# A change to a kernel

A Trainium2 kernel in Tile. Each change is traced through the code before it is run; then its result is given, and at the end why.

## The inputs

From the reference program:

~~~python
D_MODEL = 2048
BATCH = 1
SEQ = 512
DEPTH = 1
D_MIX = D_MODEL
GLA_HEADS = 4
GLA_DK = 64
GLA_DV = 128
GLA_GATE_RANK = 16
GLA_GATE_NORMALIZER = 16.0
HGRN_HEADS = 4
HGRN_DK = 128
HGRN_DV = 128
MLA_HEADS = 8
MLA_Q_RANK = 512
MLA_KV_RANK = 512
MLA_NOPE = 128
MLA_ROPE = 64
MLA_DV = 128
ROPE_THETA = 10000.0
D_FF = -(-8 * D_MODEL // (3 * 256)) * 256
CHUNK = 64
Q_BLOCK = 128
EPS = 1e-6
IN_SIZES = (
    GLA_HEADS * GLA_DK,
    GLA_HEADS * GLA_DK,
    GLA_HEADS * GLA_DV,
    GLA_GATE_RANK,
    GLA_HEADS * GLA_DV,
    HGRN_HEADS * HGRN_DK,
    HGRN_HEADS * HGRN_DK,
    HGRN_HEADS * HGRN_DV,
    HGRN_HEADS * HGRN_DV,
    MLA_Q_RANK,
    MLA_KV_RANK,
    MLA_ROPE,
)
D_IN = sum(IN_SIZES)
kernel_name = "hybrid_gla_hgrn2_mla_sandwich_trunk"
_first_inputs = setup_inputs
_narrow_inputs = setup_inputs
~~~

The reference program's inputs, by name, type and shape:

~~~text
x: float32 [1, 512, 2048]
positions: int32 [1, 512]
attn_pre_norm: float32 [1, 2048]
w_in: float32 [1, 2048, 4688]
gla_gate_w2: float32 [1, 16, 256]
gla_gate_b: float32 [1, 256]
gla_out_norm: float32 [1, 128]
hgrn_lb_logits: float32 [1, 512]
hgrn_out_norm: float32 [1, 128]
mla_q_norm: float32 [1, 512]
mla_wq_b: float32 [1, 512, 1536]
mla_kv_norm: float32 [1, 512]
mla_wkv_b: float32 [1, 512, 2048]
mla_out_norm: float32 [1, 1024]
w_out: float32 [1, 2048, 2048]
attn_post_norm: float32 [1, 2048]
ffn_pre_norm: float32 [1, 2048]
w_gate: float32 [1, 2048, 5632]
w_up: float32 [1, 2048, 5632]
w_down: float32 [1, 5632, 2048]
ffn_post_norm: float32 [1, 2048]
~~~

## The kernel

This version passes the check below. Parts that the changes do not touch are left out, as marked.

~~~python
from contextlib import ExitStack
import numpy as np
import concourse.bass as bass
import concourse.tile as tile
from concourse import mybir
F32 = mybir.dt.float32
F32R = mybir.dt.float32r
I32 = mybir.dt.int32
U8 = mybir.dt.uint8
AF = mybir.ActivationFunctionType
ALU = mybir.AluOpType
PSUM = bass.MemoryType.PSUM
P = 128
S = 512
D = 2048
KT = D // P
DFF = 5632
FT = DFF // P
EPS = 1e-6
NTT = S // P
# ... lines 21 to 26 stand in the diff
LEVELS = (64, 32, 16, 8, 4, 2, 1)
O_GQ, O_GK, O_GV, O_GLOW, O_GOUT = 0, 256, 512, 1024, 1040
O_HQ, O_HF, O_HI, O_HOUT = 1552, 2064, 2576, 3088
O_QC, O_KVC, O_KPE = 3600, 4112, 4624
C_PRE, C_POST, C_FFN = 0, 16, 32
C_MQ, C_MKV, C_MO = 48, 52, 56
C_GO, C_HO, C_LB, C_GB = 64, 65, 66, 70
C_INVF, C_SGN = 72, 73
NCC = 74
TWO_PI = 2.0 * np.pi
M23 = float(1.5 * 2 ** 23)
M34 = float(1.5 * 2 ** 34)
def _bits12(v):
    m, e = np.frexp(v)
    return float(np.ldexp(np.floor(m * 4096.0), e - 12))
CW1 = _bits12(TWO_PI)
CW2 = _bits12(TWO_PI - CW1)
CW3 = float(np.float32(TWO_PI - CW1 - CW2))
class Net:
# ... lines 46 to 51 left out
    def nm(self, s):
        self.uid += 1
        return f"{s}{self.uid}"
    def u(self, dt=F32):
        return self.U.tile([P, 512], dt, tag="u", name=self.nm("u"))
    def mx(self, dt=F32):
        return self.M.tile([P, 512], dt, tag="m", name=self.nm("m"))
    def sm(self, n=4, dt=F32):
        return self.C.tile([P, 8], dt, tag="small", name=self.nm("sm"), bufs=24)[:, :n]
    def acc(self):
        return self.PA.tile([P, 512], F32, tag="acc", name=self.nm("acc"))
    def aux(self):
        return self.PX.tile([P, 512], F32, tag="aux", name=self.nm("aux"))
    def hp(self, off=40000):
        return self.tc.high_priority(off)
    def wsplit(self, src, n=1024, pool=0):
        nc = self.nc
        with self.hp():
            st = self.R.tile([P, 1024], F32, tag="ws", name=self.nm("ws"), bufs=NWS)[:, :n]
            nc.sync.dma_start(st, src)
            h = self.R.tile([P, 1024], F32R, tag="wh", name=self.nm("wh"), bufs=NWH)[:, :n]
            nc.scalar.activation(h, st, AF.Copy)
            lo = self.R.tile([P, 1024], F32R, tag="wl", name=self.nm("wl"), bufs=NWL)[:, :n]
            d = n - pool
            nc.vector.tensor_tensor(lo[:, :d], st[:, :d], h[:, :d], op=ALU.subtract)
            if pool:
                nc.gpsimd.tensor_tensor(lo[:, d:], st[:, d:], h[:, d:], op=ALU.subtract)
        return h, lo
    def mm3(self, ps, ah, al, bh, bl, start, stop):
        mm = self.nc.tensor.matmul
        mm(ps, lhsT=ah, rhs=bh, start=start, stop=False)
        mm(ps, lhsT=ah, rhs=bl, start=False, stop=False)
        mm(ps, lhsT=al, rhs=bh, start=False, stop=stop)
    def split(self, src, hi=None, lo=None, alloc=None):
        alloc = alloc or self.u
        hi = alloc(F32R) if hi is None else hi
        lo = alloc(F32R) if lo is None else lo
        self.nc.scalar.activation(hi, src, AF.Copy)
        self.nc.vector.tensor_tensor(lo, src, hi, op=ALU.subtract)
        return hi, lo
    def gemm_fm(self, w, blk, xs, evac, ps=None):
        nk = len(xs)
        ps = ps or [self.acc(), self.acc()]
        for kc in range(nk // 4):
            wh, wl = self.wsplit(w[blk, kc])
            for k4 in range(4):
                k = kc * 4 + k4
                xh, xl = xs[k]
                for c in range(2):
                    sl = slice(k4 * 256 + c * P, k4 * 256 + (c + 1) * P)
# ... lines 102 to 105 left out
    def gemm_tm(self, w, blk, xs, evac):
        nk = len(xs)
        ps = [self.acc() for _ in range(NTT)]
        for kc in range(nk // 2):
            wh, wl = self.wsplit(w[blk, kc])
            for k2 in range(2):
                k = kc * 2 + k2
                xh, xl = xs[k]
                ws = slice(k2 * 512, (k2 + 1) * 512)
                for tt in range(NTT):
                    ts = slice(tt * P, (tt + 1) * P)
# ... lines 117 to 121 left out
    def rstd(self, ss, n, cols, eng=None):
        nc = self.nc
        eng = eng or nc.vector
        v = self.sm(cols)
        nc.vector.tensor_scalar(v, ss, 1.0 / n, EPS, op0=ALU.mult, op1=ALU.add)
        ii = self.sm(cols, I32)
        nc.vector.tensor_scalar(ii, v.bitcast(I32), 1, None, op0=ALU.logical_shift_right)
        y = self.sm(cols)
        nc.vector.tensor_scalar(y.bitcast(I32), ii, -1.0, 1597463007.0,
                                op0=ALU.mult, op1=ALU.add)
        w = self.sm(cols)
        eng.tensor_scalar(v, v, -0.5, None, op0=ALU.mult)
        for _ in range(3):
            eng.tensor_tensor(w, y, y, op=ALU.mult)
            eng.tensor_tensor(w, w, v, op=ALU.mult)
            if eng is nc.vector:
                eng.scalar_tensor_tensor(y, w, 1.5, y, op0=ALU.add, op1=ALU.mult)
            else:
                eng.tensor_scalar(w, w, 1.5, None, op0=ALU.add)
                eng.tensor_tensor(y, y, w, op=ALU.mult)
        return y
    def colsum(self, sqs, ps=None):
        ps = self.aux()[:, :NTT] if ps is None else ps
        for tt in range(NTT):
            for i, sq in enumerate(sqs):
                self.nc.tensor.matmul(ps[:, tt:tt + 1], lhsT=sq[:, tt * P:(tt + 1) * P],
                                      rhs=self.one, start=i == 0, stop=i == len(sqs) - 1)
        return ps
    def bcast(self, r):
        ps = self.aux()
        for tt in range(NTT):
            self.nc.tensor.matmul(ps[:, tt * P:(tt + 1) * P],
                                  lhsT=r[:, tt:tt + 1].broadcast_to([P, P]),
                                  rhs=self.ident, start=True, stop=True)
        return ps
    def colrms(self, sqs, n):
        return self.rstd(self.colsum(sqs), n, NTT)
    def run(self, ctx):
        tc, nc, t = self.tc, self.nc, self.t
        E = ctx.enter_context
        self.C = E(tc.tile_pool(name="cst", bufs=1))
        self.R = E(tc.tile_pool(name="ring", bufs=1))
        self.U = E(tc.tile_pool(name="uni", bufs=NU))
        self.PA = E(tc.tile_pool(name="pacc", bufs=4, space=PSUM))
        self.PX = E(tc.tile_pool(name="paux", bufs=4, space=PSUM))
        nc.scalar.preload_act_table_set("natural_log_exp_and_others")
        self.consts()
        with tc.tile_pool(name="mix", bufs=NMIX) as self.M:
            c = lambda shape, dt, name: self.M.tile(shape, dt, name=name, bufs=1)
            self.rmask = c([P, 512], F32, "rmask")
            self.causal = c([P, 640], F32, "causal")
            self.w2 = c([P, 256], F32, "w2")
            self.rbx = c([P, 512], F32, "rbx")
# ... lines 175 to 182 stand in the diff
        self.col = c([P, NCC], F32, "col")
        nc.scalar.dma_start(self.col, t["cols"])
        self.ident = c([P, P], F32, "ident")
        nc.scalar.dma_start(self.ident, t["ident"])
        self.one = c([P, 1], F32, "one")
        nc.gpsimd.memset(self.one, 1.0)
        self.lmask = c([P, 7 * 64], U8, "lmask")
    def g(self, i):
        return self.col[:, i:i + 1]
    def load_xk(self, k):
        nc, t = self.nc, self.t
        with self.hp():
            st = self.mx()
            nc.sync.dma_start(st, t["xT"][k])
            xh, xl = self.u(F32R), self.u(F32R)
            nc.scalar.activation(xh, st, AF.Copy, scale=self.g(C_PRE + k))
            nc.vector.scalar_tensor_tensor(xl, st, self.g(C_PRE + k), xh,
                                           op0=ALU.mult, op1=ALU.subtract)
            self.x.append((xh, xl))
        if k == 0:
            self.xss = st
            nc.scalar.activation(st, st, AF.Square)
        else:
            nc.scalar.activation(st, st, AF.Square)
            (nc.vector if k % 2 else nc.gpsimd).tensor_tensor(self.xss, self.xss, st, op=ALU.add)
    def first_blocks(self, w, evac):
        nc, t = self.nc, self.t
        self.x = []
        wz = self.mx(F32R)
        nc.vector.memset(wz.bitcast(F32), 0.0)
        wp = self.aux()
        for i in range(NWARM):
            nc.tensor.matmul(wp, lhsT=wz[:, :P], rhs=wz, start=True, stop=True)
        ps = [[self.acc(), self.acc()] for _ in range(2)]
        for kc in range(KT // 4):
            for b in range(2):
                if kc == 0 and b == 0:
                    self.load_xk(0)
                wh, wl = self.wsplit(w[b, kc])
# ... lines 222 to 227 left out
                for k4 in range(4):
                    k = kc * 4 + k4
                    xh, xl = self.x[k]
                    for c in range(2):
                        sl = slice(k4 * 256 + c * P, k4 * 256 + (c + 1) * P)
# ... lines 233 to 246 left out
    def mixer(self):
        nc, t = self.nc, self.t
        wf, wt = t["wf"], t["wt"]
        def scaled(dst, fn=None, mul=None):
            def ev(c, ps):
                o = self.u()
                dst.append(o)
                if mul is None:
                    nc.vector.tensor_tensor(o, ps, self.rbx, op=ALU.mult)
                else:
                    nc.vector.scalar_tensor_tensor(o, ps, mul, self.rbx,
                                                   op0=ALU.mult, op1=ALU.mult)
                if fn is not None:
                    nc.scalar.activation(o, o, fn)
            return ev
        def tokmaj(dst, fn=AF.Copy):
            def ev(tt, ps):
                o = self.u()
                dst.append(o)
                nc.scalar.activation(o, ps, fn, scale=self.rx[:, tt:tt + 1])
            return ev
        hf, hq, hi, gk, gq, gv, qc, kvc = ([] for _ in range(8))
# ... lines 269 to 296 left out
        self.gemm_tm(wt, 1, self.x, tokmaj(gv))
        self.qz = [self.u() for _ in range(4)]
# ... lines 299 to 302 left out
        del self.qz
# ... lines 304 to 312 left out
        for b in (3, 2):
            gates[b] = []
            self.gemm_tm(wt, b, self.x, tokmaj(gates[b], AF.Silu))
        del self.x
        kvn = [self.split(x) for x in kvc]
        qn = [self.split(x) for x in qc]
        def finish():
            for idx, o, r in done:
                sg = gates[2 + idx // 4]
                hs = slice(idx % 4 * P, (idx % 4 + 1) * P)
                for c in range(NTT):
                    cs = slice(c * P, (c + 1) * P)
                    nc.vector.scalar_tensor_tensor(o[:, cs], o[:, cs], r[:, c:c + 1],
                                                   sg[c][:, hs], op0=ALU.mult, op1=ALU.mult)
# ... lines 327 to 333 stand in the diff
        c = lambda n: self.C.tile([P, 4], F32, name=n)
        e, lb, self.lba, self.lbc, self.lbn = c("lbe"), c("lbv"), c("lba"), c("lbc"), c("lbn")
        nc.vector.tensor_tensor(e, lg, lg, op=ALU.subtract)
        nc.scalar.activation(e, e, AF.Exp)
        nc.vector.reciprocal(lb, e)
        nc.vector.tensor_tensor(e, e, lb, op=ALU.mult)
        nc.vector.tensor_tensor(lb, e, e, op=ALU.subtract)
# ... lines 341 to 343 left out
        nc.vector.tensor_tensor(self.lba, self.lba, e, op=ALU.add)
        nc.scalar.activation(self.lbc, lb, AF.Ln, scale=-1.0, bias=1.0)
        nc.vector.tensor_scalar(self.lbn, self.lba, -1.0, None, op0=ALU.mult)
    def softlog(self, src, bias=0.0):
        nc = self.nc
        l = self.mx()
        nc.scalar.activation(l, src, AF.Abs, bias=bias)
        nc.scalar.activation(l, l, AF.Exp, scale=-1.0)
        nc.scalar.activation(l, l, AF.Ln, bias=1.0)
        return l
    def scan(self, lg):
        b = self.mx()
        self.nc.vector.tensor_tensor_scan(b, self.rmask, lg, 0.0, op0=ALU.mult, op1=ALU.add)
        return b
    def hgrn_prep(self, h, x):
        nc = self.nc
        l = self.softlog(x)
        nc.vector.scalar_tensor_tensor(x, x, 0.0, l, op0=ALU.min, op1=ALU.subtract)
        nc.vector.tensor_scalar(x, x, self.lbc[:, h:h + 1], None, op0=ALU.add)
        l2 = self.softlog(x, self.lbn[:, h:h + 1])
        nc.vector.scalar_tensor_tensor(l, x, self.lba[:, h:h + 1], l2, op0=ALU.max, op1=ALU.add)
# ... lines 365 to 368 left out
    def low80(self):
        nc, t = self.nc, self.t
        ps = self.acc()
        for kc in range(2):
            wh, wl = self.wsplit(t["w80"][kc], 640)
            for k8 in range(8):
                k = kc * 8 + k8
                sl = slice(k8 * 80, (k8 + 1) * 80)
# ... lines 377 to 383 left out
        ps = self.aux()
        nc.tensor.matmul(ps, lhsT=self.w2[64:80, p * P:(p + 1) * P], rhs=low[64:80, :],
                         start=True, stop=True)
        z = self.mx()
        nc.scalar.activation(z, ps, AF.Identity, bias=self.g(C_GB + p))
# ... lines 389 to 391 left out
    def gla_group(self, q, k, b, esc, heads, done):
# ... lines 393 to 395 left out
        A = []
        for (_, _, p0, p1, _) in heads:
# ... lines 398 to 409 left out
        for li, s in enumerate(LEVELS):
# ... lines 411 to 430 left out
            if pair:
                qt = self.qz[self.nqz % len(self.qz)]
                self.nqz += 1
                for h in range(2):
                    hs = slice(64 * h, 64 * h + 64)
# ... lines 436 to 445 left out
            else:
                qt = self.M.tile([P, 256], F32, tag="qt", name=self.nm("qt"), bufs=4)
# ... lines 448 to 463 left out
        nc.scalar.activation(e, b, AF.Exp, scale=esc)
# ... lines 465 to 472 left out
        eb = self.sm(4)
        nc.vector.tensor_copy(eb, e.rearrange("p (c i) -> p c i", c=NTT)[:, :, P - 1])
        nc.gpsimd.tensor_tensor(e[:, P:], e[:, P:], q[:, P:], op=ALU.mult)
        ps = self.aux()
# ... lines 477 to 480 left out
        ps = self.aux()
# ... lines 482 to 485 left out
        st = self.mx()
# ... lines 487 to 493 left out
        ss = self.sm(NTT * nh)
        for hi, (v, vh, p0, p1, idx) in enumerate(heads):
# ... lines 496 to 511 left out
        rs = self.rstd(ss, P, NTT * nh)
# ... lines 513 to 532 left out
        nc.scalar.activation(self.sinT, r, AF.Sin, scale=self.g(C_SGN))
        nc.scalar.activation(r, r, AF.Sin, scale=0.5)
# ... lines 535 to 553 left out
        sqs = []
# ... lines 555 to 560 left out
        nc.vector.tensor_tensor(sqs[0], sqs[0], sqs[2], op=ALU.add)
        ps = self.bcast(self.colrms(sqs[:1], 512))
        for i, x in enumerate(xs):
            nc.vector.scalar_tensor_tensor(x, x, self.g(c0 + i), ps, op0=ALU.mult, op1=ALU.mult)
    def mla(self, qn, kvn, y):
        nc, t = self.nc, self.t
        mm = nc.tensor.matmul
        scale = (128 + 64) ** -0.5
        ssum = self.u()
        hd = {}
        vs, ropes = {}, {}
        def prep(h):
            if h % 4 == 0:
                vs[h // 4] = v = []
                def ev_v(tt, ps):
                    o = self.u()
                    nc.scalar.copy(o, ps)
                    v.append(o)
                self.gemm_tm(t["wkvv"], h // 4, kvn, ev_v)
            if h % 2 == 0:
                ps = self.acc()
                wh, wl = self.wsplit(t["wqr"][h // 2], 512)
                for k in range(4):
                    sl = slice(k * P, (k + 1) * P)
                    self.mm3(ps, wh[:, sl], wl[:, sl], *qn[k], k == 0, k == 3)
                with self.hp():
                    x = self.mx()
                    nc.scalar.copy(x, ps)
                    yy = self.mx()
                    self.rope(x, P, yy)
                    ropes[h], ropes[h + 1] = ra, rb = self.u(F32R), self.u(F32R)
                    nc.scalar.activation(ra[:64], yy[:64], AF.Copy)
                    nc.scalar.activation(rb[64:], yy[64:], AF.Copy)
                    nc.vector.tensor_tensor(yy[:64], yy[:64], ra[:64], op=ALU.subtract)
                    nc.vector.tensor_tensor(yy[64:], yy[64:], rb[64:], op=ALU.subtract)
                    nc.scalar.activation(ra[64:], yy[:64], AF.Copy)
                    nc.scalar.activation(rb[:64], yy[64:], AF.Copy)
            ps = [self.acc(), self.acc()]
            wh, wl = self.wsplit(t["wqk"][h, 0])
            for k in range(4):
                for c in range(2):
                    sl = slice(k * 256 + c * P, k * 256 + (c + 1) * P)
                    self.mm3(ps[c], wh[:, sl], wl[:, sl], *(qn, kvn)[c][k], k == 0, k == 3)
            with self.hp():
                hd[h] = self.split(ps[0]) + self.split(ps[1])
        def scores(h, tt):
            qh, ql, kh, kl = hd[h]
            rr = ropes[h]
            rs = slice(64 * (h % 2), 64 * (h % 2) + 64)
            ts = slice(tt * P, (tt + 1) * P)
# ... lines 611 to 626 left out
            nc.scalar.activation(s[:, :nk], s[:, :nk], AF.Exp, bias=nb, scale=scale,
                                 accum_out=l)
# ... lines 629 to 640 left out
        def pv(h, tt, pT):
            nonlocal po
            ts = slice(tt * P, (tt + 1) * P)
# ... lines 644 to 652 left out
            hi, lo = self.u(F32R), self.u(F32R)
# ... lines 654 to 658 left out
            else:
                sq = self.mx()
# ... lines 661 to 665 left out
        su, pu = {}, {}
        NUN = 8 * NTT
        for i in range(NUN + 3):
            if i < NUN:
                su[i] = scores(i // NTT, i % NTT)
            if i % NTT == 1 and i // NTT + 2 < 8:
                prep(i // NTT + 2)
# ... lines 673 to 675 left out
            if 0 <= j < NUN:
                pu[j] = transp(su.pop(j), (j % NTT + 1) * P)
            j = i - 3
            if j >= 0:
                pv(j // NTT, j % NTT, pu.pop(j))
        self.ssum = ssum
    def wout_chunk(self, y, b, kc, ps, ts=slice(0, S)):
        wh, wl = self.wsplit(self.t["wo"][b, kc])
        for k4 in range(4):
            k = kc * 4 + k4
            yh, yl = y[k]
            for c in range(2):
                sl = slice(k4 * 256 + c * P, k4 * 256 + (c + 1) * P)
                self.mm3(ps[c][:, ts], wh[:, sl], wl[:, sl], yh[:, ts], yl[:, ts],
                         k % 8 == 0, k % 8 == 7)
    def wout_pre(self, y):
        nc = self.nc
        for i in range(8):
            ps = self.aux()
            for c in range(NTT):
                cs = slice(c * P, (c + 1) * P)
                nc.tensor.transpose(ps[:, cs], y[i][:, cs], self.ident)
            gain = self.g(C_GO if i < 4 else C_HO)
            hi, lo = self.u(F32R), self.u(F32R)
            nc.scalar.activation(hi, ps, AF.Copy, scale=gain)
            nc.vector.scalar_tensor_tensor(lo, ps, gain, hi, op0=ALU.mult, op1=ALU.subtract)
            y[i] = (hi, lo)
        self.wps = {}
        for b in range(2):
# ... lines 705 to 782 stand in the diff
                    al = self.aux if kc else self.acc
                    ps[b, hf, kc // 2] = al()[:, :256], al()[:, :256]
                p = ps[b, hf, kc // 2]
                for k4 in range(4):
                    k = kc * 4 + k4
                    yh, yl = y[k]
                    for c in range(2):
                        sl = slice(k4 * 256 + c * P, k4 * 256 + (c + 1) * P)
                        self.mm3(p[c], wh[:, sl], wl[:, sl], yh[:, H[hf]], yl[:, H[hf]],
                                 k % 8 == 0, k % 8 == 7)
            return f
        def evac(b, hf):
            if hf == 0:
# ... lines 796 to 930 stand in the diff
                gr.append(self.u())
                nc.scalar.dma_start(gr[i], t["grow"][:, i * 512:(i + 1) * 512].broadcast_to([P, 512]))
# ... lines 933 to 939 stand in the diff
                ssc[tt] = self.C.tile([P, 4], F32, name=f"ssc{tt}")
            for c in range(2):
                cc = p * 2 + c
                f = self.u()
                nc.scalar.activation(f, ps[c], AF.Square, accum_out=ssc[tt][:, cc:cc + 1])
                nc.vector.tensor_tensor(f, ps[c], gr[cc], op=ALU.mult)
                fg[tt, cc] = f
        for p in range(2):
            ps = {tt: (self.acc(), self.aux()) for tt in range(NTT)}
            nlast = NLAST if p else 0
            for k in range(FT - nlast):
                wh, wl = self.wsplit(t["wd"][p, k])
                with self.hp():
                    hh, hl = self.split(hs[k], alloc=self.mx)
                if p == 0 and k == 8:
                    loads()
                for tt in range(NTT):
                    ts = slice(tt * P, (tt + 1) * P)
                    for c in range(2):
                        cs = slice(c * 512, (c + 1) * 512)
                        self.mm3(ps[tt][c], hh[:, ts], hl[:, ts], wh[:, cs], wl[:, cs],
                                 k == 0, k == FT - 1)
            if not p:
                for tt in range(NTT):
                    evac(p, tt, ps[tt])
                continue
            last = []
            for k in range(FT - nlast, FT):
                with self.hp():
                    st = self.R.tile([P, 1024], F32, tag="ws", name=self.nm("ws"), bufs=NWS)
                    nc.sync.dma_start(st, t["wd"][p, k])
                    last.append((self.split(hs[k], alloc=self.mx), [self.split(st[:, :512]),
                                                     self.split(st[:, 512:])]))
            for tt in range(NTT):
                ts = slice(tt * P, (tt + 1) * P)
# ... lines 975 to 978 left out
                ss = self.sm(1)
# ... lines 980 to 986 left out
def _fm(w, cols=None):
    if cols is not None:
        w = w[:, cols]
    k, n = w.shape
    return np.ascontiguousarray(
        w.reshape(k // 512, 4, P, n // 256, 256).transpose(3, 0, 2, 1, 4)
    ).reshape(n // 256, k // 512, P, 1024)
def _tm(w, cols):
    w = w[:, cols]
    k, n = w.shape
    return np.ascontiguousarray(
        w.reshape(k // 256, 2, P, n // 512, 512).transpose(3, 0, 2, 1, 4)
    ).reshape(n // 512, k // 256, P, 1024)
def _r(a, n):
    return np.arange(a, a + n)
def _layout(i):
    f = {k: np.asarray(v) for k, v in i.items()}
    a = {}
    a["xT"] = np.ascontiguousarray(
        f["x"][0].T).reshape(KT, P, S)
    w = f["w_in"][0]
    a["wf"] = _fm(w, np.concatenate([
        _r(O_HF, 512), _r(O_HQ, 512), _r(O_GK, 256), _r(O_GQ, 256),
        _r(O_QC, 512), _r(O_KVC, 512)]))
    a["wt"] = _tm(w, np.concatenate([_r(O_HI, 512), _r(O_GV, 512), _r(O_GOUT, 512),
                                     _r(O_HOUT, 512)]))
    a["w80"] = np.ascontiguousarray(
        w[:, np.concatenate([_r(O_KPE, 64), _r(O_GLOW, 16)])]
        .reshape(2, 8, P, 80).transpose(0, 2, 1, 3)).reshape(2, P, 640)
    q = f["mla_wq_b"][0]
    kv = f["mla_wkv_b"][0]
    a["wqr"] = np.ascontiguousarray(
        q[:, np.concatenate([_r(192 * h + 128, 64) for h in range(8)])]
        .reshape(4, P, 4, P).transpose(2, 1, 0, 3)).reshape(4, P, 512)
    a["wqk"] = _fm(np.concatenate(
        [m[:, c] for h in range(8) for m, c in ((q, _r(192 * h, 128)), (kv, _r(256 * h, 128)))],
# ... lines 1023 to 1030 stand in the diff
    a["pos"] = np.ascontiguousarray(f["positions"].reshape(1, S))
    a["grow"] = np.ascontiguousarray(f["ffn_post_norm"].reshape(1, D))
    T = lambda n: f[n][0].reshape(-1, P).T
    invf = np.float32(10000.0) ** (-np.arange(0, 64, 2, dtype=np.float32) / np.float32(64.0))
    sgn = np.where(np.arange(P) % 64 < 32, -1.0, 1.0).astype(np.float32)
    a["cols"] = np.ascontiguousarray(np.concatenate([
        T("attn_pre_norm"), T("attn_post_norm"), T("ffn_pre_norm"), T("mla_q_norm"),
        T("mla_kv_norm"), T("mla_out_norm"), T("gla_out_norm"), T("hgrn_out_norm"),
        T("hgrn_lb_logits"), T("gla_gate_b"), np.tile(invf, 4)[:, None], sgn[:, None]], axis=1))
    a["ident"] = np.eye(P, dtype=np.float32)
    j = np.arange(P)[:, None]
    ii = np.arange(64)[None, :]
    a["lmask"] = np.concatenate(
        [((j // (2 * s) == ii // s) & (j % (2 * s) < s)).astype(np.int32) for s in LEVELS], axis=1)
    a["rmask"] = np.ascontiguousarray(np.broadcast_to(
        (np.arange(S) % P != 0).astype(np.float32), (P, S)))
    a["causal"] = np.where(np.arange(640)[None, :] - 384 <= j, 0.0, -1e30).astype(np.float32)
    return a
def kernel(**inputs):
    import concourse.bacc as bacc
    from concourse.bass_utils import run_bass_kernel_spmd
    arrays = _layout(inputs)
# ... lines 1053 to 1059 stand in the diff
    r = run_bass_kernel_spmd(nc, [{n + "_in": v for n, v in arrays.items()}], core_ids=[0])
    return r.results[0]["out_y"].reshape(1, S, D)
~~~

## The check

Each version is built for the chip and then run in the instruction-level simulator with its race detector on. The run must end, and the outputs must be finite and agree with the reference within bounds. A version can fail by a data race, a semaphore race, a deadlock, NaN or inf, wrong values, a read of memory that it has not written, or a refusal by the build. The simulator fills memory that was never written with NaN and refuses most reads of bytes that still belong to an earlier tile. Tile gives a tile its slot at its first write; tiles of one tag take their slots in the order in which the code first writes them, while other ready work may be reordered; a deadlock over slots is found when the kernel is built. The race detector takes semaphore waits and drains, with what follows from them, as order. Queue order serves between TensorE's matmuls and transposes, except in the row-tile case below; on another engine it does not order a compute instruction's write after an earlier compute instruction's read, whatever the distance. It also counts as data races, when nothing orders them, two engines on one PSUM bank and 32-partition quadrant, reads included; two matmuls from different row tiles of one tiling mode into one bank and quadrant; and two Pool instructions in which different Q7 cores both read or both write the same 16 partitions, the cores being counted from each operand's start partition. A wait on an engine's compute instruction covers its earlier compute instructions. Most reads of SBUF or PSUM bytes last written under another tensor's name are refused, padding included.

## Change 1, to the kernel above

~~~diff
--- before.py
+++ after.py
@@ -21,6 +21,9 @@
 NU = 62
 NMIX = 17
 NEXT = 24
+NEA = 11
+NPRE = 20
+NUNIT = FT
 NLAST = 6
 NWARM = 0
 NWS, NWH, NWL = 3, 2, 2
@@ -175,8 +178,10 @@
             self.kph = c([P, 512], F32R, "kph")
             self.kpl = c([P, 512], F32R, "kpl")
             self.mixer()
+        with tc.tile_pool(name="ec", bufs=1, reuse_waits="tile") as self.EC:
+            self.wout()
         with tc.tile_pool(name="ext", bufs=NEXT, reuse_waits="tile") as self.M:
-            self.ffn()
+            self.down()
     def consts(self):
         nc, t = self.nc, self.t
         c = lambda shape, dt, name: self.C.tile(shape, dt, name=name)
@@ -327,7 +332,7 @@
                 y[idx] = o
         self.finish = finish
         self.mla(qn, kvn, y)
-        self.wout(y)
+        self.y = y
     def prep_lb(self):
         nc = self.nc
         lg = self.col[:, C_LB:C_LB + 4]
@@ -705,78 +710,59 @@
             self.wps[b] = [self.acc(), self.acc()]
             for kc in range(2):
                 self.wout_chunk(y, b, kc, self.wps[b])
-    def wout(self, y):
-        tc, nc, t = self.tc, self.nc, self.t
-        self.ms, self.xr = [], []
-        mss = self.mx()
-        def evac(b, p1, p2, ts=slice(0, S), first=True):
-            for c in range(2):
-                k = 2 * b + c
-                if first:
-                    self.ms.append(self.u())
-                m = self.ms[k][:, ts]
-                nc.vector.tensor_tensor(m, p2[c][:, ts], self.rbm[:, ts], op=ALU.mult)
-                nc.vector.tensor_tensor(m, m, p1[c][:, ts], op=ALU.add)
-                if k == 0:
-                    nc.scalar.activation(mss, m, AF.Square)
-                else:
-                    sq = self.mx()[:, ts]
-                    nc.scalar.activation(sq, m, AF.Square)
-                    (nc.vector if k > 11 else nc.gpsimd).tensor_tensor(
-                        mss[:, ts], mss[:, ts], sq, op=ALU.add)
-        def loadx(k):
-            x = self.u() if k < 8 else self.mx()
-            nc.sync.dma_start(x, t["xT"][k])
-            self.xr.append(x)
+    def wout(self):
+        tc, nc = self.tc, self.nc
+        y = self.y
+        self.ms = []
         p2 = {b: [self.aux(), self.aux()] for b in range(2)}
         for kc in range(2, 4):
             for b in range(2):
                 self.wout_chunk(y, b, kc, p2[b])
-        with self.hp():
-            for b in range(2):
-                for c in range(2):
-                    m, q = self.u(), self.mx()
-                    nc.scalar.copy(m, self.wps[b][c])
-                    nc.vector.tensor_copy(q, p2[b][c])
-                    self.ms.append(m)
-                    p2[b][c] = q
-        self.rbm = self.u()
-        nc.scalar.copy(self.rbm, self.bcast(self.colrms([self.ssum], 1024)))
-        for b in range(2):
-            for c in range(2):
-                k = 2 * b + c
-                m, q = self.ms[k], p2[b][c]
-                nc.gpsimd.tensor_tensor(q, q, self.rbm, op=ALU.mult)
-                nc.gpsimd.tensor_tensor(m, m, q, op=ALU.add)
-                sq = mss if k == 0 else q
-                nc.scalar.activation(sq, m, AF.Square)
-                if k:
-                    nc.gpsimd.tensor_tensor(mss, mss, sq, op=ALU.add)
-        for b in range(2, 6):
-            p1, p2 = [self.acc(), self.acc()], [self.aux(), self.aux()]
-            for kc in range(4):
-                self.wout_chunk(y, b, kc, (p1, p2)[kc // 2])
-            for k in range(4 * (b - 2), 4 * (b - 1)):
-                loadx(k)
+        with ExitStack() as ea:
+            self.M = ea.enter_context(tc.tile_pool(name="ea", bufs=NEA, reuse_waits="tile"))
             with self.hp():
-                evac(b, p1, p2)
-        with tc.manual_schedule(engines={mybir.EngineType.PE, mybir.EngineType.DVE,
-                                         mybir.EngineType.Activation, mybir.EngineType.Pool}):
-            self.bridge(y, mss)
-        with self.hp():
-            ss = self.sm(4)
-            nc.vector.reduce_sum(ss, self.ss2.rearrange("p (t k) -> p t k", t=NTT),
-                                 axis=mybir.AxisListType.X)
-            nc.scalar.copy(self.r2, self.bcast(self.rstd(ss, D, NTT)))
-        self.ffn_evac(0)
-    def bridge(self, y, mss):
-        nc, t = self.nc, self.t
+                for b in range(2):
+                    for c in range(2):
+                        m, q = self.u(), self.mx()
+                        nc.scalar.copy(m, self.wps[b][c])
+                        nc.vector.tensor_copy(q, p2[b][c])
+                        self.ms.append(m)
+                        p2[b][c] = q
+            with tc.manual_schedule(engines={mybir.EngineType.PE, mybir.EngineType.DVE,
+                                             mybir.EngineType.Activation, mybir.EngineType.Pool}):
+                self.bridge(p2, ea)
+    def ev(self):
+        return self.EC.tile([P, 256], F32, tag="ev", name=self.nm("ev"), bufs=5)
+    def gv(self):
+        return self.EC.tile([P, 512], F32, tag="g", name=self.nm("g"), bufs=4)
+    def bridge(self, q01, ea):
+        tc, nc, t, y = self.tc, self.nc, self.t, self.y
         H = (slice(0, 256), slice(256, 512))
-        self.us, self.hs = [], []
-        self.r2 = self.C.tile([P, 512], F32, name="r2")
+        tt_ = nc.vector.tensor_tensor
+        x2d, hd, pcd = t["x2d"], t["hd"], t["pcd"]
         ss = self.C.tile([P, 16], F32, name="ss2")
-        ps, rs, rm, sqs = {}, {}, {}, {}
-        self.x2d = t["x2d"]
+        mss = self.mx()
+        ps, rs, sqs = {}, {}, {}
+        hq = lambda: self.M.tile([P, 256], F32, tag="hq", name=self.nm("hq"), bufs=14)
+        rm = [self.EC.tile([P, 256], F32, name=f"rm{i}") for i in range(2)]
+        r2 = [self.EC.tile([P, 256], F32, name=f"r2{i}") for i in range(2)]
+        def ocolsum():
+            rs["o"] = self.colsum([self.ssum])
+        def orstd():
+            rs["o"] = self.rstd(rs["o"], 1024, NTT, nc.gpsimd)
+        def obcast():
+            rs["o"] = self.bcast(rs["o"])
+        def ocopy():
+            self.rbm = self.u()
+            nc.scalar.copy(self.rbm, rs["o"])
+        def ofix(k):
+            m, q = self.ms[k], q01[k // 2][k % 2]
+            nc.gpsimd.tensor_tensor(q, q, self.rbm, op=ALU.mult)
+            nc.gpsimd.tensor_tensor(m, m, q, op=ALU.add)
+            sq = mss if k == 0 else q
+            nc.scalar.activation(sq, m, AF.Square)
+            if k:
+                nc.gpsimd.tensor_tensor(mss, mss, sq, op=ALU.add)
         def wout_mm(b, kc, hf):
             def f(wh, wl):
                 if kc % 2 == 0:
@@ -796,135 +782,264 @@
                 self.ms += [self.u(), self.u()]
             for c in range(2):
                 m = self.ms[2 * b + c][:, H[hf]]
-                nc.vector.tensor_tensor(m, ps[b, hf, 1][c], self.rbm[:, H[hf]], op=ALU.mult)
-                nc.vector.tensor_tensor(m, m, ps[b, hf, 0][c], op=ALU.add)
+                tt_(m, ps[b, hf, 1][c], self.rbm[:, H[hf]], op=ALU.mult)
+                tt_(m, m, ps[b, hf, 0][c], op=ALU.add)
             sqs[b, hf] = []
             for c in range(2):
-                sq = self.M.tile([P, 256], F32, tag="qt", name=self.nm("qt"), bufs=4)
+                sq = hq()
                 nc.scalar.activation(sq, self.ms[2 * b + c][:, H[hf]], AF.Square)
+                if b < 7:
+                    nc.gpsimd.tensor_tensor(mss[:, H[hf]], mss[:, H[hf]], sq, op=ALU.add)
                 sqs[b, hf].append(sq)
         def colsum(hf):
             p = self.aux()
             for i in range(2):
                 tt = 2 * hf + i
                 ws = [mss[:, tt * P:(tt + 1) * P]]
-                ws += [q[:, i * P:(i + 1) * P] for q in sqs[6, hf] + sqs[7, hf]]
+                ws += [q[:, i * P:(i + 1) * P] for q in sqs[7, hf]]
                 for j, wq in enumerate(ws):
                     nc.tensor.matmul(p[:, i:i + 1], lhsT=wq, rhs=self.one,
                                      start=j == 0, stop=j == len(ws) - 1)
-            return p[:, :2]
-        def bcast(r):
+            rs[hf] = p[:, :2]
+        def rstd(hf):
+            rs[hf] = self.rstd(rs[hf], D, 2, nc.gpsimd)
+        def bcast(hf):
             p = self.aux()
             for i in range(2):
-                nc.tensor.matmul(p[:, i * P:(i + 1) * P], lhsT=r[:, i:i + 1].broadcast_to([P, P]),
+                nc.tensor.matmul(p[:, i * P:(i + 1) * P],
+                                 lhsT=rs[hf][:, i:i + 1].broadcast_to([P, P]),
                                  rhs=self.ident, start=True, stop=True)
-            return p[:, :256]
+            rs[hf] = p[:, :256]
+        def rcopy(dst, hf):
+            nc.scalar.copy(dst[hf], rs[hf])
+        xr = {}
+        def xload(hf, k):
+            xr[k] = hq()
+            nc.sync.dma_start(xr[k], t["xT"][k][:, H[hf]])
         def xk(hf, k):
-            ts = H[hf]
-            m, x = self.ms[k][:, ts], self.xr[k][:, ts]
+            m, x = self.ms[k][:, H[hf]], xr.pop(k)
             nc.vector.scalar_tensor_tensor(m, m, self.g(C_POST + k), rm[hf],
                                            op0=ALU.mult, op1=ALU.mult)
-            nc.gpsimd.tensor_tensor(x, x, m, op=ALU.add)
-        def uk(hf, k):
-            ts = H[hf]
-            x = self.xr[k][:, ts]
-            if hf == 0:
-                self.us.append((self.u(F32R), self.u(F32R)))
-            uh, ul = self.us[k][0][:, ts], self.us[k][1][:, ts]
-            gf = self.g(C_FFN + k)
-            nc.scalar.activation(uh, x, AF.Copy, scale=gf)
-            nc.vector.scalar_tensor_tensor(ul, x, gf, uh, op0=ALU.mult, op1=ALU.subtract)
+            nc.gpsimd.tensor_tensor(m, x, m, op=ALU.add)
+        trp = {}
         def tr(kq, tt):
-            p = self.aux()
+            p = trp[kq, tt] = self.aux()
             for k4 in range(4):
                 nc.tensor.transpose(p[:, k4 * P:(k4 + 1) * P],
-                                    self.xr[kq * 4 + k4][:, tt * P:(tt + 1) * P], self.ident)
+                                    self.ms[kq * 4 + k4][:, tt * P:(tt + 1) * P], self.ident)
+        def trout(kq, tt):
+            p = trp.pop((kq, tt))
             o, q = self.mx(), self.mx()
-            nc.scalar.copy(o, p)
-            nc.sync.dma_start(self.x2d[tt, kq], o)
-            nc.scalar.activation(q, o, AF.Square, accum_out=ss[:, 4 * tt + kq:4 * tt + kq + 1])
-        pf = {}
-        def ffn_mm(w, kc, hf):
+            nc.vector.tensor_copy(o, p)
+            nc.sync.dma_start(x2d[tt, kq], o)
+            nc.scalar.activation(q, p, AF.Square, accum_out=ss[:, 4 * tt + kq:4 * tt + kq + 1])
+        def rstd2(hf):
+            r = self.sm(2)
+            nc.vector.reduce_sum(r, ss[:, 8 * hf:8 * hf + 8].rearrange("p (t k) -> p t k", t=2),
+                                 axis=mybir.AxisListType.X)
+            rs[hf] = self.rstd(r, D, 2, nc.gpsimd)
+        A = {n: [None] * 8 for n in ("A11", "A12", "A22", "S1", "S2", "S3", "S4")}
+        def asplit(n, k, x):
+            a = A[n][k] = self.u(F32R)
+            nc.scalar.activation(a[:, :256], x, AF.Copy)
+            tt_(a[:, 256:], x, a[:, :256], op=ALU.subtract)
+        def uk(hf, k):
+            m = self.ms[k][:, H[hf]]
+            nc.vector.scalar_tensor_tensor(m, m, self.g(C_FFN + k), r2[hf],
+                                           op0=ALU.mult, op1=ALU.mult)
+            if hf == 0:
+                asplit(("A11", "A12")[k // 8], k % 8, m)
+        def spair(k):
+            a11, a21 = (self.ms[k][:, h] for h in H)
+            a12, a22 = (self.ms[k + 8][:, h] for h in H)
+            s = [hq() for _ in range(4)]
+            tt_(s[2], a11, a21, op=ALU.subtract)
+            tt_(s[0], a21, a22, op=ALU.add)
+            asplit("S3", k, s[2])
+            tt_(s[1], s[0], a11, op=ALU.subtract)
+            asplit("S1", k, s[0])
+            tt_(s[3], a12, s[1], op=ALU.subtract)
+            asplit("S2", k, s[1])
+            asplit("S4", k, s[3])
+            asplit("A22", k, a22)
+        un = [{} for _ in range(NUNIT)]
+        cnt = [0, 0]
+        wgu = t["wgu"]
+        def raw(pool, tag, u, q):
+            st = pool.tile([P, 1024], F32, tag=tag, name=self.nm(tag), bufs=3)
+            nc.sync.dma_start(st, wgu[u, q])
+            return st
+        def sp(x, pool=0):
+            i = cnt[0] % 3
+            cnt[0] += 1
+            a, b, n = (self.R, "", 2) if i < 2 else (self.EB, "x", 1)
+            h = a.tile([P, 1024], F32R, tag="wh" + b, name=self.nm("wh"), bufs=n)
+            nc.scalar.activation(h, x, AF.Copy)
+            lo = a.tile([P, 1024], F32R, tag="wl" + b, name=self.nm("wl"), bufs=n)
+            d = 1024 - pool
+            tt_(lo[:, :d], x[:, :d], h[:, :d], op=ALU.subtract)
+            if pool:
+                nc.gpsimd.tensor_tensor(lo[:, d:], x[:, d:], h[:, d:], op=ALU.subtract)
+            return h, lo
+        def tmp():
+            return self.EB.tile([P, 1024], F32, tag="wt", name=self.nm("wt"), bufs=4)
+        def prep(u, n, pre):
+            d = un[u]
+            if n == 1:
+                if pre:
+                    return self.wsplit(wgu[u, 0], 1024, 256)
+                d["11"] = raw(self.R, "ws", u, 0)
+                return sp(d["11"])
+            if n == 2:
+                if pre:
+                    return self.wsplit(wgu[u, 1], 1024, 256)
+                d["21"] = raw(self.R, "ws", u, 1)
+                return sp(d["21"])
+            if n == 6:
+                if u < NPRE:
+                    d["11"] = raw(self.R, "ws", u, 0)
+                    d["21"] = raw(self.R, "ws", u, 1)
+                    d["p1"], d["g"] = self.ev(), self.gv()
+                    nc.sync.dma_start(d["p1"], pcd[u, 0])
+                    nc.sync.dma_start(d["g"][:, :256], pcd[u, 1])
+                d["12"] = raw(self.EB, "wsx", u, 2)
+                d["22"] = raw(self.EB, "wsx", u, 3)
+                d["t1"], d["t2"] = tmp(), tmp()
+                tt_(d["t1"], d["12"], d["11"], op=ALU.subtract)
+                tt_(d["t2"], d["22"], d["t1"], op=ALU.subtract)
+                return sp(d["t2"])
+            if n == 7:
+                x = tmp()
+                tt_(x, d["22"], d["12"], op=ALU.subtract)
+                return sp(x)
+            if n == 5:
+                return sp(d["t1"])
+            if n == 3:
+                return sp(d["22"])
+            x = tmp()
+            tt_(x, d["t2"], d["21"], op=ALU.subtract)
+            return sp(x)
+        KIND = {1: "A11", 2: "A12", 3: "S4", 4: "A22", 5: "S1", 6: "S2", 7: "S3"}
+        def prod(u, n, pre):
             def f(wh, wl):
-                if w not in pf:
-                    al = self.aux if w else self.acc
-                    pf[w] = al(), al()
-                for k4 in range(4):
-                    k = kc * 4 + k4
-                    uh, ul = self.us[k]
-                    for c in range(2):
-                        sl = slice(k4 * 256 + c * P, k4 * 256 + (c + 1) * P)
-                        self.mm3(pf[w][c][:, H[hf]], wh[:, sl], wl[:, sl],
-                                 uh[:, H[hf]], ul[:, H[hf]], k == 0, k == KT - 1)
+                cnt[1] += 1
+                p = (self.acc if pre or cnt[1] % 2 else self.aux)()[:, :256]
+                for k in range(8):
+                    a, c = A[KIND[n]][k], slice(k * P, (k + 1) * P)
+                    self.mm3(p, wh[:, c], wl[:, c], a[:, :256], a[:, 256:], k == 0, k == 7)
+                un[u][n] = p
             return f
-        items = [(t["wo"][b, kc], wout_mm(b, kc, hf))
-                 for hf in range(2) for b in (6, 7) for kc in range(4)]
-        items += [(t[("wg", "wu")[w]][0, kc], ffn_mm(w, kc, hf))
-                  for hf in range(2) for kc in range(4) for w in range(2)]
-        TR = {21: (0, 0), 22: (0, 1), 23: (1, 0), 24: (1, 1), 25: (2, 0), 26: (2, 1), 27: (3, 0),
-              28: (3, 1)}
-        TRB = {26: [(0, 2)], 27: [(0, 3)], 28: [(1, 2), (1, 3)], 29: [(2, 2)], 30: [(2, 3), (3, 2)],
-               31: [(3, 3)]}
-        def side(i):
-            for hf, o in ((0, 0), (1, 8)):
-                j = i - o
-                if j == 4:
-                    evac(6, hf)
-                elif j == 8:
-                    evac(7, hf)
-                elif j == 10:
-                    rs[hf] = self.rstd(colsum(hf), D, 2, nc.gpsimd)
-                elif j == 12:
-                    rm[hf] = bcast(rs[hf])
-                a = 2 * (j - 13)
-                if 0 <= a < 16:
-                    xk(hf, a)
-                    xk(hf, a + 1)
-                if 2 <= a < 18:
-                    uk(hf, a - 2)
-                    uk(hf, a - 1)
-            if i in TR:
-                tr(*TR[i])
-            for z in TRB.get(i, ()):
-                tr(*z)
-        w = self.wsplit(items[0][0])
-        for i, (_, fn) in enumerate(items):
-            nxt = self.wsplit(items[i + 1][0], 1024, 256) if i + 1 < len(items) else None
-            side(i)
-            fn(*w)
-            w = nxt
-        self.ss2 = ss
-        self.pgu = pf[0], pf[1]
-    def ffn_block(self, b):
-        pg, pu = [self.acc(), self.acc()], [self.aux(), self.aux()]
-        self.pgu = pg, pu
-        for w, ps in ((self.t["wg"], pg), (self.t["wu"], pu)):
-            for kc in range(4):
-                wh, wl = self.wsplit(w[b, kc])
-                for k4 in range(4):
-                    k = kc * 4 + k4
-                    for c in range(2):
-                        sl = slice(k4 * 256 + c * P, k4 * 256 + (c + 1) * P)
-                        self.mm3(ps[c], wh[:, sl], wl[:, sl], *self.us[k], k == 0, k == KT - 1)
-    def ffn_evac(self, b):
-        nc = self.nc
-        pg, pu = self.pgu
-        with self.hp():
-            for c in range(2):
-                h = self.u() if len(self.hs) < NU - 34 else self.mx()
-                g = self.mx()
-                nc.vector.tensor_tensor(g, pg[c], self.r2, op=ALU.mult)
-                nc.scalar.activation(g, g, AF.Silu)
-                nc.vector.tensor_tensor(h, pu[c], self.r2, op=ALU.mult)
-                nc.vector.tensor_tensor(h, h, g, op=ALU.mult)
-                self.hs.append(h)
-    def ffn(self):
+        def pevac(u, n, pre):
+            d = un[u]
+            p = d.pop(n)
+            if n == 1:
+                d["p1"] = self.ev()
+                nc.scalar.copy(d["p1"], p)
+                if pre:
+                    nc.sync.dma_start(pcd[u, 0], d["p1"])
+            elif n == 2:
+                if pre:
+                    c = self.ev()
+                    tt_(c, p, d["p1"], op=ALU.add)
+                    nc.sync.dma_start(pcd[u, 1], c)
+                else:
+                    d["g"] = self.gv()
+                    tt_(d["g"][:, :256], p, d["p1"], op=ALU.add)
+            elif n == 6:
+                d["u2"] = self.ev()
+                tt_(d["u2"], p, d["p1"], op=ALU.add)
+            elif n == 7:
+                d["u3"] = self.ev()
+                tt_(d["u3"], p, d["u2"], op=ALU.add)
+            elif n == 5:
+                d["v"], d["u4"] = self.gv(), self.ev()
+                tt_(d["u4"], p, d["u2"], op=ALU.add)
+                tt_(d["v"][:, 256:], p, d["u3"], op=ALU.add)
+            elif n == 3:
+                tt_(d["v"][:, :256], p, d["u4"], op=ALU.add)
+            else:
+                tt_(d["g"][:, 256:], d["u3"], p, op=ALU.subtract)
+                nc.scalar.activation(d["g"], d["g"], AF.Silu)
+        def hout(u):
+            d = un[u]
+            tt_(d["v"], d["v"], d["g"], op=ALU.mult)
+            nc.sync.dma_start(hd[u], d["v"])
+            un[u] = None
+        items = [(lambda b=b, kc=kc: self.wsplit(t["wo"][b, kc], 1024, 256), wout_mm(b, kc, hf))
+                 for hf in range(2) for b in range(2, 8) for kc in range(4)]
+        NB = 24
+        pre_, post = {}, {}
+        def at(d, i, f, *args):
+            d.setdefault(i, []).append((f, args))
+        at(post, 0, ocolsum)
+        at(pre_, 2, orstd)
+        at(post, 3, obcast)
+        at(pre_, 5, ocopy)
+        for k in range(4):
+            at(pre_, 6 + 2 * k, ofix, k)
+        for hf in range(2):
+            o = hf * NB
+            for b in range(2, 8):
+                at(pre_, o + 4 * (b - 2) + 5, evac, b, hf)
+            z = o + NB
+            at(post, z + 1, colsum, hf)
+            at(pre_, z + 3, rstd, hf)
+            at(post, z + 3, bcast, hf)
+            at(pre_, z + 5, rcopy, rm, hf)
+            for k in range(KT):
+                at(pre_, z + 3 + k // 2, xload, hf, k)
+                at(pre_, z + 5 + k // 2, xk, hf, k)
+            for kq in range(4):
+                for tt in range(2):
+                    at(post, z + 7 + 2 * kq, tr, kq, 2 * hf + tt)
+                    at(pre_, z + 8 + 2 * kq, trout, kq, 2 * hf + tt)
+            at(pre_, z + 15, rstd2, hf)
+            at(post, z + 15, bcast, hf)
+            at(pre_, z + 17, rcopy, r2, hf)
+            if hf == 0:
+                for k in range(KT):
+                    at(pre_, z + 17 + k * 3 // 8, uk, hf, k)
+            else:
+                for k in range(8):
+                    at(pre_, z + 17 + 2 * k, uk, hf, k)
+                    at(pre_, z + 17 + 2 * k, uk, hf, k + 8)
+                    at(pre_, z + 18 + 2 * k, spair, k)
+        for u in range(NPRE):
+            for n in (1, 2):
+                i = len(items)
+                items.append((lambda u=u, n=n: prep(u, n, True), prod(u, n, True)))
+                at(pre_, i + 1, pevac, u, n, True)
+        npre = len(items)
+        for u in range(NUNIT):
+            for n in ((6, 7, 5, 3, 4) if u < NPRE else (1, 2, 6, 7, 5, 3, 4)):
+                i = len(items)
+                items.append((lambda u=u, n=n: prep(u, n, False), prod(u, n, False)))
+                at(pre_, i + 1, pevac, u, n, False)
+            at(pre_, i + 2, hout, u)
+        ready = []
+        eb = None
+        for i in range(len(items) + 2):
+            for f, args in sorted(pre_.get(i, ()), key=lambda v: v[0] is not rcopy):
+                f(*args)
+            look = i + (1 if i + 1 < npre else 2)
+            while len(ready) <= min(look, len(items) - 1):
+                if len(ready) == npre:
+                    ea.close()
+                    eb = ea.enter_context(tc.tile_pool(name="eb", bufs=1, reuse_waits="tile"))
+                    self.EB = eb
+                ready.append(items[len(ready)][0]())
+            if i < len(items):
+                items[i][1](*ready[i])
+                ready[i] = None
+            for f, args in post.get(i, ()):
+                f(*args)
+    def down(self):
         nc, t = self.nc, self.t
-        for b in range(1, DFF // 256):
-            self.ffn_block(b)
-            self.ffn_evac(b)
-        hs = self.hs
-        del self.us
+        hs = []
+        for k in range(FT):
+            h = self.u() if k < NU - 34 else self.mx()
+            nc.sync.dma_start(h, t["hd"][k])
+            hs.append(h)
         gr, x2 = [], {}
         def loads():
             for i in range(4):
@@ -933,7 +1048,7 @@
             for tt in range(NTT):
                 for c in range(4):
                     x2[tt, c] = self.u()
-                    nc.scalar.dma_start(x2[tt, c], self.x2d[tt, c])
+                    nc.scalar.dma_start(x2[tt, c], t["x2d"][tt, c])
         fg, ssc = {}, {}
         def evac(p, tt, ps):
             if p == 0:
@@ -1023,8 +1138,9 @@
         axis=1))
     a["wkvv"] = _tm(kv, np.concatenate([_r(256 * h + 128, 128) for h in range(8)]))
     a["wo"] = _fm(f["w_out"][0])
-    a["wg"] = _fm(f["w_gate"][0])
-    a["wu"] = _fm(f["w_up"][0])
+    a["wgu"] = np.ascontiguousarray(np.stack([f["w_gate"][0], f["w_up"][0]])
+                                    .reshape(2, 2, 8, P, FT, P).transpose(4, 0, 1, 3, 2, 5)
+                                    ).reshape(FT, 4, P, 1024)
     a["wd"] = np.ascontiguousarray(
         f["w_down"][0].reshape(FT, P, 2, 1024).transpose(2, 0, 1, 3))
     a["w2"] = np.ascontiguousarray(f["gla_gate_w2"][0])
@@ -1053,7 +1169,8 @@
     nc = bacc.Bacc("TRN2", target_bir_lowering=False, num_devices=1)
     t = {n: nc.dram_tensor(n + "_in", v.shape, mybir.dt.from_np(v.dtype),
                            kind="ExternalInput").ap() for n, v in arrays.items()}
-    t["x2d"] = nc.dram_tensor("x2d", (4, 4, P, 512), F32, kind="Internal").ap()
+    for n, shape in (("x2d", (4, 4, P, 512)), ("hd", (FT, P, 512)), ("pcd", (NPRE, 2, P, 256))):
+        t[n] = nc.dram_tensor(n, shape, F32, kind="Internal").ap()
     out = nc.dram_tensor("out_y", (S, D), F32, kind="ExternalOutput").ap()
     with tile.TileContext(nc, schedule_with_timeline_sim=True) as tc, ExitStack() as ctx:
         Net(tc, t, out).run(ctx)
~~~

### Trace

1. The diff, hunk by hunk.
 - Constants: `NEA = 11`, `NPRE = 20`, `NUNIT = FT` (44).
 - `run`: new pool `ec` around `wout()`; `ext` now serves `down()`.
 - `mixer`: keeps `self.y` instead of calling `wout(y)`.
 - `wout`/`bridge`: new pool `ea` (tag `m`, 11 bufs; `hq`, 14 bufs), then `eb`. The old square sum and loops over b become scheduled dictionaries `pre_` and `post`. `mss` moves into `bridge`.
 - FFN: seven block products per 128-column unit, with DRAM scratch `hd` and `pcd`.
 - `_layout`: `wgu` replaces `wg` and `wu`. `kernel`: three Internal tensors.
 - `down`: reloads `hd` and `x2d`.

2. Weight layout. `.reshape(2, 2, 8, P, FT, P).transpose(4, 0, 1, 3, 2, 5)` gives [unit, gate/up, k half, p, k8, f], reshaped to (44, 4, 128, 1024). So q 0 is gate/low k (B11), 1 gate/high k (B21), 2 up/low k (B12), 3 up/high k (B22). `prod` slices `k * P` for k 0 to 7, which matches k8. Closed.

3. Is the seven-product algebra right? With S1 = A21+A22, S2 = S1-A11, S3 = A11-A21, S4 = A12-S2, `spair` computes these into `s[0]`, `s[1]`, `s[2]`, `s[3]` and splits them under the same names. `prep` makes T1 = B12-B11, T2 = B22-T1, T3 = B22-B12, T4 = T2-B21. In `pevac`: u2 = P6+P1, u3 = P7+u2, u4 = P5+u2. Up gets P3+u4 for tokens 0 to 255 and P5+u3 for 256 to 511; gate gets P1+P2 and u3-P4. These are C12, C22, C11, C21. Closed by `tt_(d["g"][:, 256:], d["u3"], p, op=ALU.subtract)`.

4. Space, in bytes per partition. U: 62 × 2048 = 126976. R: (3+2+2) × 4096 = 28672. `ec`: 5 × 1024 + 4 × 2048 + 4 × 1024 = 17408. `ea`: 11 × 2048 + 14 × 1024 = 36864. `eb`: 3 × 4096 + 4096 + 4096 + 4 × 4096 = 36864, the same. Sum 209920. Printed C tiles, padded to 32 bytes: 320 + 512 + 32 + 448 + 768 + 160 + 64 + 128 = 2432. Total 212352 against the 208 KiB (212992) that the Trainium skill's SBUF page gives as approximately usable. It fits by about 500 bytes on the printed lines; any C tile in omitted lines is not counted.

5. Does U run out under the fixed engine order? At item 41, y takes 32, `ms` 16 and `rbm` 1, so 49. `uk(0, k)` at `z + 17 + k * 3 // 8`, z = 24, has allocated 3 tiles after 41, then 6, 8, 11 (item 44: 60 in all). At 45 it reaches 14, but item 44 was the last user of y[0..3], so 8 are free: 55. Later, `spair` takes 5 and its last reads free two `ms` tiles: 32 + 40 - 14 = 58 at k = 7. Below 62. Closed.

6. Is `self.M` used after `ea.close()`? The close comes when `len(ready)` is `npre` = 48 + 40 = 88. At i = 86 `look` is 87, at i = 87 it is 89, so the close is at i = 87. The last `hq` user is `spair(7)` at 48 + 18 + 14 = 80. Closed by `at(pre_, z + 18 + 2 * k, spair, k)`.

7. Who writes `mss` before it is first read? `mss = self.mx()` only names a tile. The writers are `ofix`, `sq = mss if k == 0 else q` followed by `nc.scalar.activation(sq, m, AF.Square)`, and `evac`, `nc.gpsimd.tensor_tensor(mss[:, H[hf]], mss[:, H[hf]], sq, op=ALU.add)` for b < 7. The second also reads it. No memset of `mss` stands in the printed `bridge`, which is shown in full around these lines.

8. First trips of the item loop by hand.
 - i = 0: `pre_` is empty; items 0 and 1 are split; item 0 (b 2, kc 0, hf 0) runs; post `ocolsum`.
 - i = 2: `orstd`. i = 3: item 3 (b 2, kc 3) ends b 2; post `obcast`.
 - i = 5: `ocopy` was registered first, then `evac(2, 0)` from `at(pre_, o + 4 * (b - 2) + 5, evac, b, hf)`, with o = 0 and b = 2, giving 5. The sort only moves `rcopy` forward and is stable.
 - i = 6: `ofix(0)` from `at(pre_, 6 + 2 * k, ofix, k)`.
 So `evac(2, 0)` is emitted before `ofix(0)`.

9. Does `evac(2, 0)` really reach the add? `hf == 0` appends ms[4] and ms[5]; the DVE forms m from the PSUM pairs and `rbm`; the ACT squares it into `hq`; `if b < 7` holds for b = 2, so Pool executes the add twice, reading `mss[:, 0:256]`. Nothing has written those bytes as `mss`. Could dependency tracking or reordering rescue it? The Pool engine is among the engines of `manual_schedule`, and the code's order puts this read first, so `ofix(0)` becomes a later writer, ordered after it. The read is of unwritten bytes on every schedule.

10. What lies in those bytes? The `ea` pool occupies space that earlier pools (`mix`) used, so they either still belong to an earlier tile, where the read is refused, or were never written. Even without a refusal, `ofix(0)` would then overwrite all 512 columns of `mss`, dropping b = 2's squares for tokens 0 to 255, and `rm[0]` would be wrong.

11. Remaining places, briefly. For hf = 1, `evac(2, 1)` is at 29, after all `ofix` calls (6, 8, 10, 12), so only the first half's first trip is affected; `evac(3, 0)` is at 9, after `ofix(0)`. GpSimd operands: `rstd` reads PSUM on `nc.vector` only, and Pool operands `v`, `y`, `w` are SBUF tiles; `ofix` reads q and m, both SBUF copies. No PSUM operand reaches Pool. Closed. `pcd` and `hd` are written before their reloads in the code's order (pre units at items 48 to 87, reload in kind 6 afterwards), so the DRAM contents have writers.

12. Ranking. The read of `mss` at i = 5 before its initial write at i = 6 comes early in the bridge, and is certain on every schedule. The lost b = 2 term would show only later, as wrong values. The forecast is a refused read of memory that has not been written under that tile.

Verdict before the run: it reads memory that it has not written, or goes out of bounds (chance of passing: 3 in 100).

### Result

The version read memory that it had not written, or went out of bounds.

~~~text
RuntimeError: Attempt to read data for sbuf tensor m1139_5634 (id: 929) accessed memory that's potentially conflicting with
  - m844_4564 (line 61, 
~~~

## Trying a fix

Step 9 found it: likely `mss` is m1139_5634, an `mx()` tile of pool `ea`; m844_4564, line 61, is the earlier `mx()` tile whose bytes it would read. The message is cut. `ofix(0)` must be emitted between `ocopy` and `evac(2, 0)`.

~~~diff
--- before.py
+++ after.py
@@ -977,5 +977,5 @@
         at(pre_, 5, ocopy)
         for k in range(4):
-            at(pre_, 6 + 2 * k, ofix, k)
+            at(pre_, 5 + 2 * k, ofix, k)
         for hf in range(2):
             o = hf * NB
~~~

At index 5 the registration order becomes `ocopy`, `ofix(0)`, `evac(2, 0)`, and the stable sort keeps it. The Square of `ofix(0)` then writes all 512 columns of `mss` before the first Pool add reads them. The other fixes move to 7, 9 and 11 and only add. No tile count or space total changes. The remaining risk is a second fault in the seven-product phase or in `down`, which the early stop hid. Chance of passing: 84 in 100.

The patched version passed the check.

The run confirms that `ofix(0)` ahead of `evac(2, 0)` removes the refused read, and no second fault showed; the patched version was not run on a chip. The patch cures the fault and gives up no part of the change. "must be emitted between" is too strong: a memset of `mss`, with `ofix(0)` adding to it instead of overwriting, would also serve. No other printed place shows the slip.

## Why change 1 failed

The deciding rule is that an accumulator's overwriting first write has to come before its first accumulate; it follows from the code and from the check's refusal of bytes that belong to an earlier tile. Before the change, the loop with `sq = mss if k == 0 else q` stood ahead of the `evac` calls for b from 2.

A chip would give wrong values (not run): `rm[0]` would lack the b = 2 squares.

The trace in hindsight. Steps 7 to 9 decided it, and they hold.

Step 10 left open whether the bytes were unwritten or an earlier tile's; the message reports a conflict with an earlier tile. Step 4's spare bytes left out any constant tiles in omitted lines; the run got past the build, so space did not stop it.

To carry over. When straight-line code is turned into a table of steps with index offsets, work out the index and registration order of an accumulator's initialising write against its first accumulate, as here for `mss`.
